# A change to a kernel

A Trainium2 kernel in Tile. Each change is traced through the code before it is run; then its result is given, and at the end why.

## The inputs

From the reference program:

~~~python
D_MODEL = 2048
BATCH = 1
SEQ = 256
DEPTH = 1
N_META = 16
BLOCK = 128
META_PAD = BLOCK - N_META
EPS = 1e-6
HEAD_DIM = 128
MIX_WIDTH = D_MODEL
POOL_WIDTH = MIX_WIDTH // 4
ML_WIDTH = (MIX_WIDTH - POOL_WIDTH) // 2
SB_WIDTH = MIX_WIDTH - POOL_WIDTH - ML_WIDTH
ML_HEADS = ML_WIDTH // HEAD_DIM
ML_DV = HEAD_DIM
ML_DQK = HEAD_DIM // 2
ML_QK_WIDTH = ML_HEADS * ML_DQK
ML_CONV = 4
SB_HEADS = SB_WIDTH // HEAD_DIM
SB_DH = HEAD_DIM
POOL_WINDOWS = (2, 4, 8, 16)
POOL_GROUPS = len(POOL_WINDOWS)
POOL_CH = POOL_WIDTH // POOL_GROUPS
FFN_HIDDEN = -(-(8 * D_MODEL) // (3 * 256)) * 256
IN_SIZES = (ML_QK_WIDTH, ML_QK_WIDTH, ML_WIDTH, ML_WIDTH, ML_HEADS, ML_HEADS,
            SB_WIDTH, SB_WIDTH, SB_WIDTH, POOL_WIDTH)
IN_WIDTH = sum(IN_SIZES)
kernel_name = "hymba_mlstm_stickbreak_pool_hybrid"
_drawn_inputs = setup_inputs
def setup_inputs(seed: int = 0) -> dict:
    key = jax.random.key(seed)
    ks = jax.random.split(key, 16)
    f32 = jnp.float32
    nrm = lambda k, shape, s: jax.random.normal(k, shape, f32) * s
    gain = lambda k: 1.0 + nrm(k, (DEPTH, D_MODEL), 0.02)
    fg_b = jnp.tile(jnp.linspace(3.0, 6.0, ML_HEADS, dtype=f32)[None, :], (DEPTH, 1)) + nrm(ks[5], (DEPTH, ML_HEADS), 0.1)
    return {
        'x': nrm(ks[0], (BATCH, SEQ, D_MODEL), 1.0),
        'meta_tokens': nrm(ks[1], (N_META, D_MODEL), 1.0),
        'w_in': nrm(ks[2], (DEPTH, D_MODEL, IN_WIDTH), D_MODEL ** -0.5),
        'ml_conv_w': nrm(ks[3], (DEPTH, ML_CONV, 2 * ML_QK_WIDTH), ML_CONV ** -0.5),
        'ml_igate_b': nrm(ks[4], (DEPTH, ML_HEADS), 0.1),
        'ml_fgate_b': fg_b,
        'pool_w': nrm(ks[6], (DEPTH, POOL_GROUPS, POOL_CH, POOL_CH), POOL_CH ** -0.5),
        'pool_scale': 1.0 + nrm(ks[7], (DEPTH, POOL_GROUPS, POOL_CH), 0.02),
        'w_out': nrm(ks[8], (DEPTH, MIX_WIDTH, D_MODEL), MIX_WIDTH ** -0.5),
        'g_mix_pre': gain(ks[9]),
        'g_mix_post': gain(ks[10]),
        'g_ffn_pre': gain(ks[11]),
        'g_ffn_post': gain(ks[12]),
        'w_gate_up': nrm(ks[13], (DEPTH, D_MODEL, 2 * FFN_HIDDEN), D_MODEL ** -0.5),
        'w_down': nrm(ks[14], (DEPTH, FFN_HIDDEN, D_MODEL), FFN_HIDDEN ** -0.5),
    }
def setup_inputs(seed=0):
    import zlib
    import numpy as np
    out = dict(_drawn_inputs(seed))
    spreads = {}
    factors = {'ml_igate_b': 64.0,
     'pool_scale': 4.75,
     'g_mix_pre': 2.711,
     'g_mix_post': 3.476,
     'g_ffn_pre': 3.502,
     'g_ffn_post': 18.044}
    for name, (base, spread) in spreads.items():
        noise = np.random.default_rng([zlib.crc32(name.encode()), seed]).standard_normal(out[name].shape)
        drawn = base * np.exp(spread * noise) if base else spread * noise
        out[name] = __import__('jax').numpy.asarray(drawn.astype(out[name].dtype))
    for name, factor in factors.items():
        out[name] = (out[name] * factor).astype(out[name].dtype)
    return out
~~~

## The kernel

This version passes the check below.

~~~python
import math
from collections import deque
from contextlib import ExitStack
import concourse.bass as bass
import concourse.tile as tile
from concourse import mybir
from concourse.masks import make_identity
from concourse._compat import with_exitstack
F32 = mybir.dt.float32
F32R = mybir.dt.float32r
BF16 = mybir.dt.bfloat16
AF = mybir.ActivationFunctionType
ALU = mybir.AluOpType
AX = mybir.AxisListType
PSUM = bass.MemoryType.PSUM
P = 128
D = 2048
KT = D // P
NMETA = 16
NT = 256
T = NMETA + NT
HID = 5632
NF = HID // P
EPS = 1e-6
NH = 6
WINDOWS = (2, 4, 8, 16)
OQ, OK, OV, OO, OG, OSQ, OSK, OSV, OP = 0, 384, 768, 1536, 2304, 2316, 3084, 3852, 4620
MB = 1024
KEEP = 0
NEG = -1.0e30
BIG = 3.0e38
@with_exitstack
def tile_hybrid_layer(
    ctx: ExitStack,
    tc: tile.TileContext,
    x: bass.AP,
    meta: bass.AP,
    w_in: bass.AP,
    conv_w: bass.AP,
    ig_b: bass.AP,
    fg_b: bass.AP,
    pool_w: bass.AP,
    pool_scale: bass.AP,
    w_out: bass.AP,
    g_mix_pre: bass.AP,
    g_mix_post: bass.AP,
    g_ffn_pre: bass.AP,
    g_ffn_post: bass.AP,
    w_gu: bass.AP,
    w_down: bass.AP,
    out: bass.AP,
):
    nc = tc.nc
    vec, act, pe, pool, sp = nc.vector, nc.scalar, nc.tensor, nc.gpsimd, nc.sync
    cst = ctx.enter_context(tc.tile_pool(name="cst", bufs=1))
    rawp = ctx.enter_context(tc.tile_pool(name="rawp", bufs=1, side="right"))
    wp = ctx.enter_context(tc.tile_pool(name="wp", bufs=1))
    dr = ctx.enter_context(tc.tile_pool(name="dr", bufs=1, space=bass.MemoryType.DRAM))
    big = ctx.enter_context(tc.tile_pool(name="big", bufs=1))
    psa = ctx.enter_context(tc.tile_pool(name="psa", bufs=1, space=PSUM))
    psm = ctx.enter_context(tc.tile_pool(name="psm", bufs=4, space=PSUM))
    uid = [0]
    def nm(s):
        uid[0] += 1
        return f"{s}_{uid[0]}"
    def acc(i):
        return psa.tile([P, 512], F32, tag=f"acc{i}", name=nm("acc"))
    def mx():
        return psm.tile([P, 512], F32, tag="mx", name=nm("mx"))
    RAWB, HILOB = 3, 4
    def load(view, nk, w):
        raw = rawp.tile([P, 2 * MB], F32, tag="raw", name=nm("raw"), bufs=RAWB)
        r = raw[:, : nk * w].rearrange("p (k c) -> p k c", c=w)
        sp.dma_start(out=r, in_=view)
        return r
    def split(r, nk, w, where=None):
        hi = (where or wp).tile([P, MB], F32R, tag="hi", name=nm("hi"), bufs=HILOB)
        lo = (where or wp).tile([P, MB], F32R, tag="lo", name=nm("lo"), bufs=HILOB)
        h = hi[:, : nk * w].rearrange("p (k c) -> p k c", c=w)
        l = lo[:, : nk * w].rearrange("p (k c) -> p k c", c=w)
        act.copy(out=h, in_=r)
        vec.tensor_tensor(out=l, in0=r, in1=h.bitcast(F32), op=ALU.subtract)
        return h, l
    def mm3(o, wh, wl, xh, xl, start, stop, **kw):
        pe.matmul(o, lhsT=wh, rhs=xh, start=start, stop=False, **kw)
        pe.matmul(o, lhsT=wh, rhs=xl, start=False, stop=False, **kw)
        pe.matmul(o, lhsT=wl, rhs=xh, start=False, stop=stop, **kw)
    ident = cst.tile([P, P], F32, name="ident")
    make_identity(nc, ident)
    ones = cst.tile([P, P], F32, name="ones")
    vec.memset(ones, 1.0)
    neghalf = cst.tile([P, 4], F32, name="neghalf")
    vec.memset(neghalf, -0.5)
    act.preload_act_table_set("natural_log_exp_and_others")
    def inv_rms(dst, ss, n):
        vec.tensor_scalar(out=ss, in0=ss, scalar1=1.0 / D, scalar2=EPS, op0=ALU.mult, op1=ALU.add)
        pool.tensor_tensor(out=dst, in0=ss, in1=neghalf[: ss.shape[0], :n], op=ALU.pow)
    xhi = big.tile([P, KT * T], F32R, tag="xhi", name="xhi").rearrange("p (k t) -> p k t", t=T)
    xlo = big.tile([P, KT * T], F32R, tag="xlo", name="xlo").rearrange("p (k t) -> p k t", t=T)
    mixst = ExitStack()
    mp = mixst.enter_context(tc.tile_pool(name="mp", bufs=1))
    wk = mixst.enter_context(tc.tile_pool(name="wk", bufs=1))
    xin = big.tile([P, 2, D], F32, tag="mixhi", name="xin")
    mt = mp.tile([P, D], F32, tag="mt", name="mt")[:NMETA, :]
    x_v = x.rearrange("o (i p) d -> p (o i) d", p=P)
    row0 = wk.tile([P, 928], F32, tag="slot1", name="row0", bufs=1)[:16, :P]
    rows = wk.tile([P, 928], F32, tag="slot0", name="rows", bufs=1)[:44, :P]
    igb = mp.tile([NH, 1], F32, name="igb")
    fgb = mp.tile([38, 1], F32, name="fgb")
    pw = mp.tile([P, 4, P], F32, name="pw")
    def win_view(k0, nk, c0, w):
        return w_in[0, k0 * P : (k0 + nk) * P, c0 : c0 + w].rearrange("(k p) c -> p k c", p=P)
    def load_x(a, b):
        sp.dma_start(out=xin[:, :, a * P : b * P], in_=x_v[:, :, a * P : b * P])
    chunks = {}
    def load0(a, b):
        chunks[a] = load(win_view(a, b - a, OG, 396), b - a, 396)
    sp.dma_start(out=row0, in_=g_mix_pre.rearrange("o (a b) -> (o a) b", b=P))
    load_x(0, 2)
    sp.dma_start(out=mt, in_=meta)
    load0(0, 2)
    load_x(2, 4)
    load0(2, 4)
    load_x(4, 8)
    load0(4, 8)
    load_x(8, 12)
    load_x(12, 16)
    pool.dma_start(out=rows[0:16, :], in_=g_ffn_pre.rearrange("o (a b) -> (o a) b", b=P))
    pool.dma_start(out=rows[16:20, :], in_=pool_scale.rearrange("o g c -> (o g) c"))
    pool.dma_start(out=rows[20:44, :], in_=conv_w.rearrange("o k (a b) -> (o k a) b", b=P))
    pool.dma_start(out=igb, in_=ig_b.rearrange("o h -> h o"))
    pool.dma_start(out=fgb[32:38, :], in_=fg_b.rearrange("o h -> h o"))
    pool.dma_start(out=pw, in_=pool_w[0].rearrange("g c d -> c g d"))
    tri = mp.tile([P, P], F32, name="tri")
    pool.memset(tri, 1.0)
    pool.affine_select(out=tri, in_=tri, compare_op=ALU.is_ge, fill=0.0, base=0,
                       pattern=[[-1, P]], channel_multiplier=1)
    SEG = ((0, 256, 0, NMETA), (256, 400, 112, 0), (400, 416, 240, 0))
    sbm = mp.tile([P, 416], F32, name="sbm")
    mlm = mp.tile([P, 416], F32, name="mlm")
    pool.memset(sbm, 0.0)
    pool.memset(mlm, 0.0)
    for a, b, _, base in SEG:
        pool.affine_select(out=sbm[:, a:b], in_=sbm[:, a:b], compare_op=ALU.is_gt, fill=NEG, base=base,
                           pattern=[[1, b - a]], channel_multiplier=-1)
        pool.affine_select(out=mlm[:, a:b], in_=mlm[:, a:b], compare_op=ALU.is_ge, fill=BIG, base=base,
                           pattern=[[1, b - a]], channel_multiplier=-1)
    gw = big.tile([P, 2, KT, 64], F32R, tag="mixlo", name="gw")
    pool.memset(gw.bitcast(F32), 0.0)
    cols = cst.tile([P, 44], F32, name="cols")
    gmc = cst.tile([P, 16], F32, name="gmc")
    pc = mx()
    for _ in range(8):
        pe.matmul(pc[:, :P], lhsT=ones, rhs=ones, start=True, stop=True)
    pe.transpose(pc[:, :16], row0, ident[:16, :16])
    vec.tensor_copy(out=gmc, in_=pc[:, :16])
    C_GF, C_PS, C_CW = 0, 16, 20
    def other_cols():
        pc = mx()
        pe.transpose(pc[:, :44], rows, ident[:44, :44])
        vec.tensor_copy(out=cols, in_=pc[:, :44])
    ssx = mp.tile([P, 3, 4], F32, name="ssx")
    vec.memset(ssx, 0.0)
    def x_squares():
        for c in range(4):
            cs = slice(c * 512, (c + 1) * 512)
            for i, (src, n) in enumerate(((xin[:, 0, cs], P), (xin[:, 1, cs], P), (mt[:, cs], NMETA))):
                jk = wk.tile([P, 512], BF16, tag="jk", name=nm("jk"), bufs=1)
                act.activation(jk[:n], src, AF.Square, accum_out=ssx[:n, i, c : c + 1])
    def x_trans(k):
        pt = mx()
        ks = slice(k * P, (k + 1) * P)
        pe.transpose(pt[:, 0:NMETA], mt[:, ks], ident[:NMETA, :NMETA])
        pe.transpose(pt[:, NMETA : NMETA + P], xin[:, 0, ks], ident)
        pe.transpose(pt[:, NMETA + P : T], xin[:, 1, ks], ident)
        g = gmc[:, k : k + 1]
        act.activation(xhi[:, k, :], pt[:, :T], AF.Identity, scale=g)
        vec.scalar_tensor_tensor(out=xlo[:, k, :], in0=pt[:, :T], scalar=g, in1=xhi[:, k, :].bitcast(F32),
                                 op0=ALU.mult, op1=ALU.subtract)
    rb = mp.tile([P, T], F32, name="rb")
    def x_norm():
        s1 = mp.tile([P, 3], F32, name="s1")
        vec.tensor_reduce(out=s1, in_=ssx, axis=AX.X, op=ALU.add)
        r1 = mp.tile([P, 3], F32, name="r1")
        inv_rms(r1, s1, 3)
        pr = mx()
        for j, (a, b) in enumerate(((NMETA, NMETA + P), (NMETA + P, T), (0, NMETA))):
            n = b - a
            dg = itile(P)
            vec.tensor_scalar(out=dg[:n, :n], in0=ident[:n, :n], scalar1=r1[:n, j : j + 1], scalar2=None, op0=ALU.mult)
            pe.matmul(pr[:, a:b], lhsT=ones[:n, :], rhs=dg[:n, :n], start=True, stop=True)
        vec.tensor_copy(out=rb, in_=pr[:, :T])
    sbq = [mp.tile([P, NT], F32, name=f"sbq{h}") for h in range(NH)]
    sbk = [mp.tile([P, 3 * P], F32, name=f"sbk{h}") for h in range(NH)]
    sbv = [mp.tile([P, 3, P], F32, name=f"sbv{h}") for h in range(NH)]
    mlq = [mp.tile([P, NT], F32, name=f"mlq{h}") for h in range(NH)]
    mlk = [mp.tile([P, 3 * P], F32, name=f"mlk{h}") for h in range(3)]
    mlv = [mp.tile([P, 3, P], F32, name=f"mlv{h}") for h in range(NH)]
    sig = []
    ready = set()
    def sig_tile():
        if not sig:
            sig.append(mp.tile([P, D], F32, tag="mt", name="sig"))
        return sig[0]
    def mlo_of(h):
        return sig_tile()[:, h * NT : (h + 1) * NT]
    for kk in sbk + mlk:
        pool.memset(kk[:, T:], 0.0)
    for qq in mlq:
        pool.memset(qq, 0.0)
    for vv in sbv + mlv:
        pool.memset(vv[:, 2, :], 0.0)
    mixt = {}
    def mix_tiles():
        if not mixt:
            for s in ("hi", "lo"):
                mixt[s] = big.tile([P, KT * NT], F32R, tag=f"mix{s}", name=f"mix{s}").rearrange(
                    "p (k t) -> p k t", t=NT)
        return mixt["hi"], mixt["lo"]
    def slot_tile(i):
        return wk.tile([P, 928], F32, tag=f"slot{i}", name=nm("slot"), bufs=1)
    def itile(w=T):
        return wk.tile([P, T + 4], F32, tag="im", name=nm("im"), bufs=4)[:, :w]
    M_r = mp.tile([NH, 2, T], F32, name="M_r")
    M_d = dr.tile([NH, 2, NT], F32, name="M_d")
    ucol = mp.tile([P, 3, NH], F32, name="ucol")
    pool.memset(ucol, 0.0)
    def gates(pg):
        f = itile()
        e = itile()
        ig = itile()
        b = itile()
        F = slice(32, 38)
        vec.tensor_tensor(out=f[F], in0=pg[F, :T], in1=rb[F], op=ALU.mult)
        vec.tensor_scalar(out=f[F], in0=f[F], scalar1=fgb[F], scalar2=None, op0=ALU.add)
        act.activation(e[F], f[F], AF.Abs)
        act.activation(e[F], e[F], AF.Exp, scale=-1.0)
        act.activation(e[F], e[F], AF.Ln, bias=1.0)
        vec.scalar_tensor_tensor(out=f[F], in0=f[F], scalar=0.0, in1=e[F], op0=ALU.min, op1=ALU.subtract)
        act.copy(out=b[:NH], in_=f[F])
        vec.tensor_tensor(out=ig[:NH], in0=pg[:NH, :T], in1=rb[:NH], op=ALU.mult)
        vec.tensor_scalar(out=ig[:NH], in0=ig[:NH], scalar1=igb, scalar2=None, op0=ALU.add)
        cb = itile()
        vec.tensor_tensor_scan(out=cb[:NH], data0=b[:NH], data1=b[:NH], initial=0.0, op0=ALU.add, op1=ALU.bypass)
        u = sig_tile()[:NH, NH * NT : NH * NT + T]
        vec.tensor_tensor(out=u, in0=ig[:NH], in1=cb[:NH], op=ALU.subtract)
        vec.tensor_tensor_scan(out=M_r[:, 0, :], data0=u, data1=u, initial=0.0, op0=ALU.max, op1=ALU.bypass)
        vec.tensor_tensor(out=cb[:NH], in0=M_r[:, 0, :], in1=cb[:NH], op=ALU.add)
        act.activation(M_r[:, 1, :], cb[:NH], AF.Exp, scale=-1.0)
        pool.dma_start(out=M_d, in_=M_r[:, :, NMETA:])
        yield
        pu = mx()
        for j, (a, n) in enumerate(((0, P), (P, P), (2 * P, NMETA))):
            pe.transpose(pu[:n, j * 8 : j * 8 + NH], u[:, a : a + n], ident[:NH, :NH])
        for j, n in enumerate((P, P, NMETA)):
            vec.tensor_copy(out=ucol[:n, j, :], in_=pu[:n, j * 8 : j * 8 + NH])
    def vals(vt, dst):
        pv = mx()
        pe.transpose(pv[:, 0:P], vt[:, 0:P], ident)
        pe.transpose(pv[:, P : 2 * P], vt[:, P : 2 * P], ident)
        pe.transpose(pv[:NMETA, 2 * P : 3 * P], vt[:, 2 * P : T], ident)
        act.copy(out=dst[:, 0:2, :], in_=pv[:, 0 : 2 * P].rearrange("p (a b) -> p a b", b=P))
        vec.tensor_copy(out=dst[:NMETA, 2, :], in_=pv[:NMETA, 2 * P : 3 * P])
        yield
    def scores(k, q):
        pz = mx()
        pe.matmul(pz[:, 0:256], lhsT=k[:, 0:P], rhs=q, start=True, stop=True)
        pe.matmul(pz[:, 256:400], lhsT=k[:, P : 2 * P], rhs=q[:, 112:256], start=True, stop=True)
        pe.matmul(pz[:, 400:416], lhsT=k[:, 2 * P : 3 * P], rhs=q[:, 240:256], start=True, stop=True)
        return pz
    def weighted(po, v, w, start=True):
        pe.matmul(po, lhsT=v(0), rhs=w[:, 0:256], start=start, stop=False, skip_group_check=True)
        pe.matmul(po[:, 112:256], lhsT=v(1), rhs=w[:, 256:400], start=False, stop=False, skip_group_check=True)
        pe.matmul(po[:, 240:256], lhsT=v(2), rhs=w[:, 400:416], start=False, stop=True, skip_group_check=True)
    def stick(h, w):
        mhi, mlo_ = mix_tiles()
        pz = scores(sbk[h], sbq[h])
        zm, s = w[:, 0:416], w[:, 416:832]
        vec.tensor_tensor(out=zm, in0=pz[:, :416], in1=sbm, op=ALU.add)
        act.activation(s, zm, AF.Abs)
        act.activation(s, s, AF.Exp, scale=-1.0)
        act.activation(s, s, AF.Ln, bias=1.0)
        vec.scalar_tensor_tensor(out=s, in0=zm, scalar=0.0, in1=s, op0=ALU.max, op1=ALU.add)
        yield
        pr = mx()
        pe.matmul(pr[:, 0:416], lhsT=tri, rhs=s, start=True, stop=False, skip_group_check=True)
        pe.matmul(pr[:, 112:256], lhsT=ones, rhs=s[:, 256:400], start=False, stop=False, skip_group_check=True)
        pe.matmul(pr[:, 112:400].rearrange("p (a b) -> p a b", b=144)[:, :, 128:144], lhsT=ones,
                  rhs=s[:, 400:416].unsqueeze(1).broadcast_to([P, 2, 16]), start=False, stop=True, skip_group_check=True)
        vec.tensor_tensor(out=zm, in0=zm, in1=pr[:, :416], op=ALU.subtract)
        act.activation(zm, zm, AF.Exp)
        yield
        po = mx()
        v = sbv[h]
        weighted(po[:, :NT], lambda j: v[:, j, :], zm)
        act.copy(out=mhi[:, NH + h, :], in_=po[:, :NT])
        vec.tensor_tensor(out=mlo_[:, NH + h, :], in0=po[:, :NT], in1=mhi[:, NH + h, :].bitcast(F32), op=ALU.subtract)
        ready.add(NH + h)
    def conv(xp, cb, isk):
        t0 = 0 if isk else NMETA
        n = T - t0
        def w(k):
            c = C_CW + k * NH + cb
            return cols[:, c : c + 1]
        y = itile(n)
        e = itile(n)
        act.activation(y, xp[:, t0 : t0 + n], AF.Copy, scale=w(0))
        for k in range(1, 4):
            vec.scalar_tensor_tensor(out=y, in0=xp[:, t0 + k : t0 + k + n], scalar=w(k), in1=y,
                                     op0=ALU.mult, op1=ALU.add)
        act.activation(e, y, AF.Exp, scale=-1.0)
        act.activation(e, e, AF.Copy, bias=1.0)
        vec.reciprocal(out=e, in_=e)
        if isk:
            vec.scalar_tensor_tensor(out=mlk[cb - 3][:, :T], in0=y, scalar=0.125, in1=e, op0=ALU.mult, op1=ALU.mult)
        else:
            for j in range(2):
                hs = slice(64 * j, 64 * j + 64)
                vec.tensor_tensor(out=mlq[2 * cb + j][hs], in0=y[hs], in1=e[hs], op=ALU.mult)
        yield
    def mlstm(h, w):
        mhi, mlo_ = mix_tiles()
        pb = w[:, 416:928].rearrange("p (a t) -> p a t", t=NT)
        pool.dma_start(out=pb, in_=M_d[h : h + 1].broadcast_to([P, 2, NT]))
        yield
        dn, em = pb[:, 0, :], pb[:, 1, :]
        e = w[:, 0:416]
        for j, (a, b, t0, _) in enumerate(SEG):
            vec.scalar_tensor_tensor(out=e[:, a:b], in0=pb[:, 0, t0:NT], scalar=ucol[:, j, h : h + 1], in1=mlm[:, a:b],
                                     op0=ALU.subtract, op1=ALU.max)
        act.activation(e, e, AF.Exp, scale=-1.0)
        pz = scores(mlk[h // 2], mlq[h])
        vec.tensor_tensor(out=e, in0=pz[:, :416], in1=e, op=ALU.mult)
        act.copy(out=dn[:, 0:112], in_=e[:, 0:112])
        vec.tensor_tensor(out=dn[:, 112:256], in0=e[:, 112:256], in1=e[:, 256:400], op=ALU.add)
        vec.tensor_tensor(out=dn[:, 240:256], in0=dn[:, 240:256], in1=e[:, 400:416], op=ALU.add)
        yield
        pn = mx()
        v = mlv[h]
        weighted(pn[:, 0:NT], lambda j: v[:, j, :], e)
        pe.matmul(pn[:, NT : 2 * NT], lhsT=ones, rhs=dn, start=False, stop=True, skip_group_check=True)
        act.activation(dn, pn[:, NT : 2 * NT], AF.Abs)
        vec.tensor_tensor(out=dn, in0=dn, in1=em, op=ALU.max)
        vec.reciprocal(out=dn, in_=dn)
        vec.tensor_tensor(out=dn, in0=pn[:, 0:NT], in1=dn, op=ALU.mult)
        yield
        vec.tensor_tensor(out=dn, in0=dn, in1=mlo_of(h), op=ALU.mult)
        act.copy(out=mhi[:, h, :], in_=dn)
        vec.tensor_tensor(out=mlo_[:, h, :], in0=dn, in1=mhi[:, h, :].bitcast(F32), op=ALU.subtract)
        ready.add(h)
    def sigmoid(so):
        act.activation(so, so, AF.Exp, scale=-1.0)
        act.activation(so, so, AF.Copy, bias=1.0)
        vec.reciprocal(out=so, in_=so)
        yield
    def pooling_sums(g, u):
        pair = [itile(), itile()]
        s, n, lo = u, 1, first("pool", g)
        while n < WINDOWS[g]:
            s2 = pair[0] if s is not pair[0] else pair[1]
            lo += n
            vec.tensor_tensor(out=s2[:, lo:T], in0=s[:, lo:T], in1=s[:, lo - n : T - n], op=ALU.add)
            s, n = s2, 2 * n
        y = wk.tile([P, T + 4], F32, tag="vt", name=nm("y"), bufs=4)[:, :NT]
        vec.scalar_tensor_tensor(out=y, in0=s[:, NMETA:T], scalar=1.0 / WINDOWS[g], in1=u[:, NMETA:T],
                                 op0=ALU.mult, op1=ALU.subtract)
        quick.append([clock[0] + PLAG, pooling(g, y), None])
    def pooling(g, y):
        mhi, mlo_ = mix_tiles()
        pp = mx()
        pe.matmul(pp[:, :NT], lhsT=pw[:, g, :], rhs=y, start=True, stop=True)
        sc = cols[:, C_PS + g : C_PS + g + 1]
        act.activation(mhi[:, 12 + g, :], pp[:, :NT], AF.Identity, scale=sc)
        vec.scalar_tensor_tensor(out=mlo_[:, 12 + g, :], in0=pp[:, :NT], scalar=sc,
                                 in1=mhi[:, 12 + g, :].bitcast(F32), op0=ALU.mult, op1=ALU.subtract)
        ready.add(12 + g)
        yield
    quick, active, queue = [], [], deque()
    clock, spaced = [0], [0]
    LAG, SLOTS, HP, PLAG, VLAG = 8, 3, 1, 10, 5
    free = deque(range(SLOTS))
    def step(entries):
        for ent in entries:
            if ent[0] <= clock[0]:
                entries.remove(ent)
                with tc.high_priority(offset=HP):
                    more = next(ent[1], ent) is not ent
                if more:
                    ent[0] = clock[0] + LAG
                    entries.append(ent)
                elif ent[2] is not None:
                    free.append(ent[2])
                return True
        return False
    def tick():
        clock[0] += 1
        while queue and len(active) < SLOTS:
            fn, h = queue.popleft()
            sl = free.popleft()
            active.append([0, fn(h, slot_tile(sl)), sl])
        if not step(quick):
            step(active)
    seen = [0] * NH
    def ml_ready(i):
        seen[i] += 1
        if seen[i] == 2:
            queue.append((mlstm, i))
    QS = 1.0 / math.sqrt(128.0)
    def evac(kind, i, pt):
        r = slice(NMETA, T)
        if kind == "sbq":
            vec.scalar_tensor_tensor(out=sbq[i], in0=pt[:, :NT], scalar=QS, in1=rb[:, r], op0=ALU.mult, op1=ALU.mult)
        elif kind == "sbk":
            vec.tensor_tensor(out=sbk[i][:, :T], in0=pt[:, :T], in1=rb, op=ALU.mult)
        elif kind in ("sbv", "v"):
            vt = wk.tile([P, T + 4], F32, tag="vt", name=nm("vt"), bufs=4)[:, :T]
            vec.tensor_tensor(out=vt, in0=pt[:, :T], in1=rb, op=ALU.mult)
            quick.append([clock[0] + VLAG, vals(vt, (sbv if kind == "sbv" else mlv)[i]), None])
            if kind == "sbv":
                queue.append((stick, i))
            else:
                ml_ready(i)
        elif kind in ("q", "k"):
            xp = wk.tile([P, T + 4], F32, tag="vt", name=nm("xp"), bufs=4)[:, : T + 3]
            f = first(kind, i)
            if f == 0:
                vec.memset(xp[:, 0:3], 0.0)
            vec.tensor_tensor(out=xp[:, 3 + f : T + 3], in0=pt[:, : T - f], in1=rb[:, f:], op=ALU.mult)
            spaced[0] = max(clock[0] + 1, spaced[0] + 5)
            quick.append([spaced[0], conv(xp, i + (3 if kind == "k" else 0), kind == "k"), None])
        elif kind == "o":
            so = mlo_of(i)
            vec.tensor_tensor(out=so, in0=pt[:, :NT], in1=rb[:, r], op=ALU.mult)
            spaced[0] = max(clock[0] + 1, spaced[0] + 4)
            quick.append([spaced[0], sigmoid(so), None])
            ml_ready(i)
        elif kind == "pool":
            u = itile()
            f = first(kind, i)
            vec.tensor_tensor(out=u[:, f:], in0=pt[:, : T - f], in1=rb[:, f:], op=ALU.mult)
            pooling_sums(i, u)
    base = {"sbq": OSQ, "sbk": OSK, "sbv": OSV, "q": OQ, "k": OK, "v": OV, "o": OO, "pool": OP}
    plan = [
        "sbq0 sbq1 sbq2",
        "q0 q1 sbq3 sbq4",
        "q2 k0 sbq5 sbk0",
        "k1 k2 sbk1 sbk2",
        "sbk3 sbk4 sbk5",
        "sbv0 sbv1 sbv2 sbv3",
        "sbv4 sbv5 o0 o1",
        "o2 o3 o4 o5",
        "v0 v1 v2 v3",
        "v4 v5 pool0",
        "pool1 pool2 pool3",
    ]
    groups = [[(t[:-1], int(t[-1])) for t in line.split()] for line in plan]
    def first(kind, i):
        if kind in ("sbq", "o"):
            return NMETA
        if kind == "q":
            return NMETA - 4
        if kind == "pool":
            return NMETA - WINDOWS[i]
        return 0
    def load_group(ka, kb, blocks):
        nb = len(blocks)
        starts = [base[kind] + P * i for kind, i in blocks]
        raw = rawp.tile([P, 2 * MB], F32, tag="raw", name=nm("raw"), bufs=RAWB)
        r = raw[:, : (kb - ka) * nb * P].rearrange("p (k c) -> p k c", c=nb * P)
        j = 0
        while j < nb:
            e = j + 1
            while e < nb and starts[e] == starts[e - 1] + P:
                e += 1
            sp.dma_start(out=r[:, :, j * P : e * P], in_=win_view(ka, kb - ka, starts[j], (e - j) * P))
            j = e
        return r
    for gi, blocks in enumerate(groups):
        nb = len(blocks)
        w = P * nb
        accs = [acc(b) for b in range(nb)]
        pg = acc(3) if gi == 0 else None
        if gi == 0:
            spans = [(0, 2), (2, 4), (4, 8), (8, 12), (12, 16)]
        else:
            spans = [(4 * c, 4 * c + 4) for c in range(4)]
        for ka, kb in spans:
            if gi == 0:
                for k in range(0 if ka == 0 else kb, min(KT, 2 * kb if kb < 4 else kb + 4)):
                    x_trans(k)
                if ka == 8:
                    x_squares()
                    other_cols()
                r = chunks[ka] if ka in chunks else load(win_view(ka, kb - ka, OG, 396), kb - ka, 396)
            else:
                r = load_group(ka, kb, blocks)
            subs = []
            for k0 in range(ka, kb, 2):
                rs = r[:, k0 - ka : k0 - ka + 2]
                if gi == 0:
                    gsrc = rs[:, :, 0:12].rearrange("p k (a b) -> p k a b", a=2)
                    dst = [gw[:, j, k0 : k0 + 2, :].rearrange("p k (a b) -> p k a b", a=2)[:, :, :, 0:6]
                           for j in range(2)]
                    for a in range(2):
                        act.copy(out=dst[0][:, :, a], in_=gsrc[:, :, a])
                        vec.tensor_tensor(out=dst[1][:, :, a], in0=gsrc[:, :, a], in1=dst[0][:, :, a].bitcast(F32),
                                          op=ALU.subtract)
                    rs = rs[:, :, 12:]
                subs.append((k0, split(rs, 2, w)))
            last = kb == KT
            passes = [subs] if last else [[s] for s in subs]
            for ss in passes:
                for b, (kind, i) in enumerate(blocks):
                    ts = slice(first(kind, i), T)
                    n = T - ts.start
                    for k0, (h, l) in ss:
                        for kk in range(2):
                            k = k0 + kk
                            bs = slice(b * P, (b + 1) * P)
                            mm3(accs[b][:, :n], h[:, kk, bs], l[:, kk, bs], xhi[:, k, ts], xlo[:, k, ts],
                                k == 0, k == KT - 1)
                        tick()
                    if last:
                        if gi == 0 and b == 0:
                            x_norm()
                        evac(kind, i, accs[b])
                if gi == 0:
                    for k0, _ in ss:
                        for k in (k0, k0 + 1):
                            mm3(pg[:38, :T], gw[:, 0, k, 0:38], gw[:, 1, k, 0:38], xhi[:, k, :], xlo[:, k, :],
                                k == 0, k == KT - 1)
                    if last:
                        quick.append([0, gates(pg), None])
    mhi, mlo_ = mix_tiles()
    def ktile_product(wview, nk, half, accs, lhs, on_block, ticks=False, before_tail=None, after=None):
        def three(k, i, j, h, l):
            lh, ll = lhs(k, i)
            o, js = accs[i][j], slice(j * 512, (j + 1) * 512)
            pe.matmul(o, lhsT=lh, rhs=h[:, 0, js], start=k == 0, stop=False)
            pe.matmul(o, lhsT=lh, rhs=l[:, 0, js], start=False, stop=False)
            pe.matmul(o, lhsT=ll, rhs=h[:, 0, js], start=False, stop=k == nk - 1)
        pend = []
        for ci in range(0, nk, 2):
            r = load(wview(ci, half), 2, 1024)
            for kk in range(2):
                pend.append((ci + kk, split(r[:, kk : kk + 1], 1, 1024)))
            if ci + 4 < nk:
                for k, (h, l) in pend:
                    for i in range(2):
                        for j in range(2):
                            three(k, i, j, h, l)
                        if ticks:
                            tick()
                pend = []
            if after:
                after()
        if before_tail:
            before_tail()
        for i in range(2):
            for j in range(2):
                for k, (h, l) in pend:
                    three(k, i, j, h, l)
                on_block(i, j)
    mixorder = [NH + h for h in range(NH)] + [0, 1, 2, 3, 12, 13, 14, 15, 4, 5]
    def wout_view(ci, half):
        k0 = mixorder[ci]
        return w_out[0, k0 * P : (k0 + 2) * P, half * 1024 : (half + 1) * 1024].rearrange("(k p) c -> p k c", p=P)
    def lhs_mix(k, i):
        kk = mixorder[k]
        while kk not in ready:
            tick()
        ts = slice(i * P, (i + 1) * P)
        return mhi[:, kk, ts], mlo_[:, kk, ts]
    def post_evac(accs, i, cb, yt, gt, ss):
        j = cb % 2
        cs = slice(cb * 512, (cb + 1) * 512)
        jk = fp.tile([P, 512], BF16, tag="jk", name=nm("jk"))
        act.activation(jk, accs[i][j], AF.Square, accum_out=ss[:, i, cb : cb + 1])
        if cb == 2:
            vec.tensor_reduce(out=pre[:, i : i + 1], in_=ss[:, i, 0:3], axis=AX.X, op=ALU.add)
            vec.tensor_scalar(out=pre[:, i : i + 1], in0=pre[:, i : i + 1], scalar1=1.0 / D, scalar2=EPS,
                              op0=ALU.mult, op1=ALU.add)
        if cb == 3:
            ms = fp.tile([P, 1], F32, tag="s1", name=nm("ms"), bufs=2)
            vec.scalar_tensor_tensor(out=ms, in0=ss[:, i, 3:4], scalar=1.0 / D, in1=pre[:, i : i + 1],
                                     op0=ALU.mult, op1=ALU.add)
            pool.tensor_tensor(out=rr[:, 0, i : i + 1], in0=ms, in1=neghalf[:, :1], op=ALU.pow)
        vec.tensor_tensor(out=yt[:, i, cs], in0=accs[i][j], in1=gt[:, cs], op=ALU.mult)
    held = []
    flat = [acc(b) for b in range(4)]
    accs0 = [flat[0:2], flat[2:4]]
    ktile_product(wout_view, KT, 0, accs0, lhs_mix, lambda i, j: held.append((i, j)), ticks=True)
    assert not queue and not active and not quick
    mixst.close()
    fp = ctx.enter_context(tc.tile_pool(name="fp", bufs=1, side="right"))
    ft = ctx.enter_context(tc.tile_pool(name="ft", bufs=1, side="right"))
    exst = ExitStack()
    ex = exst.enter_context(tc.tile_pool(name="ex", bufs=4))
    yp = exst.enter_context(tc.tile_pool(name="yp", bufs=1))
    h2 = fp.tile([P, 2, D], F32, name="h2")
    gpost = yp.tile([P, D], F32, name="gmp")
    act.dma_start(out=gpost, in_=g_mix_post.broadcast_to([P, D]))
    act.dma_start(out=h2, in_=x_v)
    yg = yp.tile([P, 2, D], F32, name="yg")
    ssy = fp.tile([P, 2, 4], F32, name="ssy")
    ss2 = fp.tile([P, 2, 4], F32, name="ss2")
    rr = fp.tile([P, 2, 2], F32, name="rr")
    pre = fp.tile([P, 2], F32, name="pre")
    for i, j in held:
        post_evac(accs0, i, j, yg, gpost, ssy)
    flat = [mx() for _ in range(4)]
    accs1 = [flat[0:2], flat[2:4]]
    x2hi = big.tile([P, KT * T], F32R, tag="xhi", name="x2hi")[:, : KT * NT].rearrange("p (k t) -> p k t", t=NT)
    x2lo = big.tile([P, KT * T], F32R, tag="xlo", name="x2lo")[:, : KT * NT].rearrange("p (k t) -> p k t", t=NT)
    def gu_view(k0, c0):
        return w_gu[0, k0 * P : (k0 + 4) * P, c0 : c0 + 512].rearrange("(k p) c -> p k c", p=P)
    def norm2():
        for i in range(2):
            for cb in range(4):
                jk = fp.tile([P, 512], BF16, tag="jk", name=nm("jk"))
                act.activation(jk, h2[:, i, cb * 512 : (cb + 1) * 512], AF.Square, accum_out=ss2[:, i, cb : cb + 1])
            s1 = fp.tile([P, 1], F32, tag="s1", name=nm("s1"), bufs=2)
            vec.tensor_reduce(out=s1, in_=ss2[:, i, :], axis=AX.X, op=ALU.add)
            inv_rms(rr[:, 1, i : i + 1], s1, 1)
    def gu_load(c, gi, s, where=None):
        r = load(gu_view(c * 4, s * HID + gi * 512), 4, 512)
        return [(c * 4 + 2 * j, split(r[:, 2 * j : 2 * j + 2], 2, 512, where)) for j in range(2)]
    def gu_part(banks, s, i, subs):
        ts = slice(i * P, (i + 1) * P)
        for k0, (h, l) in subs:
            for kk in range(2):
                k = k0 + kk
                o = banks[s][i]
                pe.matmul(o, lhsT=x2hi[:, k, ts], rhs=h[:, kk, :], start=k == 0, stop=False)
                pe.matmul(o, lhsT=x2hi[:, k, ts], rhs=l[:, kk, :], start=False, stop=False)
                pe.matmul(o, lhsT=x2lo[:, k, ts], rhs=h[:, kk, :], start=False, stop=k == KT - 1)
    def gu_evac(banks, i, hg):
        sc = rr[:, 1, i : i + 1]
        g = hg[:, i, :]
        act.activation(g, banks[0][i], AF.Silu, scale=sc)
        vec.scalar_tensor_tensor(out=g, in0=banks[1][i], scalar=sc, in1=g, op0=ALU.mult, op1=ALU.mult)
    hidden = ([], [])
    def hidden_tile(pool_, nk, **kw):
        for s in range(2):
            tag = {"tag": kw["tag"][s]} if kw else {}
            q = pool_.tile([P, nk, NT], F32R, name=f"hid{s}_{nk}", **tag)
            hidden[s].extend(q[:, k : k + 4] for k in range(0, nk - 3, 4))
    def hidden_split(gi):
        act.copy(out=hidden[0][gi], in_=turned(gi))
        vec.tensor_tensor(out=hidden[1][gi], in0=turned(gi), in1=hidden[0][gi].bitcast(F32), op=ALU.subtract)
    def hidden_out(gi, hg):
        if gi == 0:
            hidden_tile(big, 16, tag=("mixhi", "mixlo"))
        src = hg.rearrange("p i (b j s) -> p i b j s", j=4, s=32)
        dst = turned(gi).rearrange("p b (i a r) -> p i b a r", i=2, r=32)
        for j in range(4):
            for a in range(4):
                vec.transpose(out=dst[32 * j : 32 * j + 32, :, :, a, :], in_=src[32 * a : 32 * a + 32, :, :, j, :])
            if j % 2:
                yield
        if gi < 7:
            hidden_split(gi)
        yield
    def hidden_rest():
        yield from later
        hidden_tile(big, 17, tag=("xhi", "xlo"))
        for gi in range(7, 11):
            hidden_split(gi)
            yield
    fg_split, later = {}, iter(())
    fg_banks = []
    def four(gi):
        f = [mx() for _ in range(4)] if gi % 2 == 0 else [acc(b) for b in range(4)]
        return [f[0:2], f[2:4]]
    def fg_begin():
        fg_banks.extend(four(0))
        for s in range(2):
            gu_part(fg_banks, s, 0, fg_split[s])
    def fg_rest():
        for s in range(2):
            gu_part(fg_banks, s, 1, fg_split[s])
        norm2()
        exst.close()
    def done(i, j):
        if i == 1 and j == 1:
            fg_begin()
        with tc.high_priority():
            finish_mix(i, j)
    def finish_mix(i, j):
        post_evac(accs1, i, 2 + j, yg, gpost, ssy)
        if j == 0:
            return
        ts = slice(i * P, (i + 1) * P)
        for cb in range(4):
            pt = acc(cb)
            if i == 1 and cb == 0:
                for _ in range(KEEP):
                    pe.matmul(pt[:, :P], lhsT=ones, rhs=ones, start=True, stop=True)
            step = 256 if cb == 0 else 512
            for c0 in range(cb * 512, cb * 512 + 512, step):
                cs = slice(c0, c0 + step)
                vec.scalar_tensor_tensor(out=h2[:, i, cs], in0=yg[:, i, cs], scalar=rr[:, 0, i : i + 1],
                                         in1=h2[:, i, cs], op0=ALU.mult, op1=ALU.add)
            for j in range(4):
                k = cb * 4 + j
                pe.transpose(pt[:, j * P : (j + 1) * P], h2[:, i, k * P : (k + 1) * P], ident)
            for j in range(4):
                k = cb * 4 + j
                g = cols[:, C_GF + k : C_GF + k + 1]
                act.activation(x2hi[:, k, ts], pt[:, j * P : (j + 1) * P], AF.Identity, scale=g)
                vec.scalar_tensor_tensor(out=x2lo[:, k, ts], in0=pt[:, j * P : (j + 1) * P], scalar=g,
                                         in1=x2hi[:, k, ts].bitcast(F32), op0=ALU.mult, op1=ALU.subtract)
    ktile_product(wout_view, KT, 1, accs1, lhs_mix, done, before_tail=lambda: fg_split.update((s, gu_load(0, 0, s, ex)) for s in range(2)))
    fg_rest()
    hp = ctx.enter_context(tc.tile_pool(name="hp", bufs=1))
    hx = ctx.enter_context(tc.tile_pool(name="hx", bufs=1))
    turn = hx.tile([P, 4, 4, NT], F32, tag="turn", name="turn")
    def turned(gi):
        return turn[:, (gi + 1) % 4]
    for gi in range(11):
        banks = fg_banks if gi == 0 else four(gi)
        hg = ft.tile([P, 2, 512], F32, tag="hg", name=nm("hg"))
        for c in range(1 if gi == 0 else 0, 4):
            for s in range(2):
                subs = gu_load(c, gi, s)
                if c == 3:
                    for i in range(2):
                        gu_part(banks, s, i, subs)
                        if s == 1:
                            gu_evac(banks, i, hg)
                else:
                    for sub in subs:
                        for i in range(2):
                            gu_part(banks, s, i, [sub])
            next(later, None)
        if gi == 4:
            hidden_tile(hp, 12)
        later = hidden_out(gi, hg)
    rest = hidden_rest()
    gpost2 = hx.tile([P, D], F32, name="gfp")
    pool.dma_start(out=gpost2, in_=g_ffn_post.broadcast_to([P, D]))
    ssz = fp.tile([P, 2, 4], F32, name="ssz")
    def wd_view(ci, half):
        return w_down[0, ci * P : (ci + 2) * P, half * 1024 : (half + 1) * 1024].rearrange("(k p) c -> p k c", p=P)
    yg2 = []
    def yg2_tile():
        yg2.append(hx.tile([P, 2, D], F32, tag="turn", name="yg2"))
    out_v = out.rearrange("o (i p) d -> p (o i) d", p=P)
    for half in range(2):
        flat = [acc(b) for b in range(4)] if half == 0 else [mx() for _ in range(4)]
        accs = [flat[0:2], flat[2:4]]
        def lhs_h(k, i):
            ts = slice(i * P, (i + 1) * P)
            return hidden[0][k // 4][:, k % 4, ts], hidden[1][k // 4][:, k % 4, ts]
        def done2(i, j, half=half, accs=accs):
            with tc.high_priority():
                finish_ffn(i, j, half, accs)
        def finish_ffn(i, j, half, accs):
            post_evac(accs, i, 2 * half + j, yg2[0], gpost2, ssz)
            if half == 0 or j == 0:
                return
            for c0, c1 in ((0, 640), (640, 1280), (1280, 1792), (1792, 2048)):
                cs = slice(c0, c1)
                vec.scalar_tensor_tensor(out=yg2[0][:, i, cs], in0=yg2[0][:, i, cs], scalar=rr[:, 0, i : i + 1],
                                         in1=h2[:, i, cs], op0=ALU.mult, op1=ALU.add)
                sp.dma_start(out=out_v[:, i, cs], in_=yg2[0][:, i, cs])
        if half == 0:
            ktile_product(wd_view, NF, half, accs, lhs_h, done2, before_tail=yg2_tile, after=lambda: next(rest, None))
        else:
            ktile_product(wd_view, NF, half, accs, lhs_h, done2)
_INS = ['x', 'meta_tokens', 'w_in', 'ml_conv_w', 'ml_igate_b', 'ml_fgate_b', 'pool_w', 'pool_scale', 'w_out',
        'g_mix_pre', 'g_mix_post', 'g_ffn_pre', 'g_ffn_post', 'w_gate_up', 'w_down']
_OUTS = [((1, 256, 2048), 'float32')]
def kernel(**inputs):
    import numpy as _np
    import concourse.bacc as _bacc
    import concourse.tile as _tile
    from concourse import mybir as _mybir
    from concourse.bass_utils import run_bass_kernel_spmd as _run
    nc = _bacc.Bacc("TRN2", target_bir_lowering=False, num_devices=1)
    arrays, args = {}, []
    for name in _INS:
        a = _np.ascontiguousarray(inputs[name])
        arrays[f"in_{name}_dram"] = a
        args.append(nc.dram_tensor(f"in_{name}_dram", a.shape, _mybir.dt.from_np(a.dtype), kind="ExternalInput").ap())
    for i, (shape, dtype) in enumerate(_OUTS):
        dt = _mybir.dt.from_np(_np.dtype(dtype))
        args.append(nc.dram_tensor(f"out_{i}_dram", shape, dt, kind="ExternalOutput").ap())
    with _tile.TileContext(nc) as tc:
        tile_hybrid_layer(tc, *args)
    r = _run(nc, [arrays], core_ids=[0])
    got = tuple(r.results[0][f"out_{i}_dram"] for i in range(len(_OUTS)))
    return got[0]
~~~

## The check

Each version is built for the chip and then run in the instruction-level simulator with its race detector on. The run must end, and the outputs must be finite and agree with the reference within bounds. A version can fail by a data race, a semaphore race, a deadlock, NaN or inf, wrong values, a read of memory that it has not written, or a refusal by the build. The simulator fills memory that was never written with NaN and refuses most reads of bytes that still belong to an earlier tile. Tile gives a tile its slot at its first write; tiles of one tag take their slots in the order in which the code first writes them, while other ready work may be reordered; a deadlock over slots is found when the kernel is built. The race detector takes semaphore waits and drains, with what follows from them, as order. Queue order serves between TensorE's matmuls and transposes, except in the row-tile case below; on another engine it does not order a compute instruction's write after an earlier compute instruction's read, whatever the distance. It also counts as data races, when nothing orders them, two engines on one PSUM bank and 32-partition quadrant, reads included; two matmuls from different row tiles of one tiling mode into one bank and quadrant; and two Pool instructions in which different Q7 cores both read or both write the same 16 partitions, the cores being counted from each operand's start partition. A wait on an engine's compute instruction covers its earlier compute instructions. Most reads of SBUF or PSUM bytes last written under another tensor's name are refused, padding included.

## Change 1, to the kernel above

~~~diff
--- before.py
+++ after.py
@@ -68,10 +68,10 @@
     def mx():
         return psm.tile([P, 512], F32, tag="mx", name=nm("mx"))
     RAWB, HILOB = 3, 4
-    def load(view, nk, w):
+    def load(view, nk, w, q=sp):
         raw = rawp.tile([P, 2 * MB], F32, tag="raw", name=nm("raw"), bufs=RAWB)
         r = raw[:, : nk * w].rearrange("p (k c) -> p k c", c=w)
-        sp.dma_start(out=r, in_=view)
+        q.dma_start(out=r, in_=view)
         return r
     def split(r, nk, w, where=None):
         hi = (where or wp).tile([P, MB], F32R, tag="hi", name=nm("hi"), bufs=HILOB)
@@ -91,7 +91,6 @@
     vec.memset(ones, 1.0)
     neghalf = cst.tile([P, 4], F32, name="neghalf")
     vec.memset(neghalf, -0.5)
-    act.preload_act_table_set("natural_log_exp_and_others")
     def inv_rms(dst, ss, n):
         vec.tensor_scalar(out=ss, in0=ss, scalar1=1.0 / D, scalar2=EPS, op0=ALU.mult, op1=ALU.add)
         pool.tensor_tensor(out=dst, in0=ss, in1=neghalf[: ss.shape[0], :n], op=ALU.pow)
@@ -103,6 +102,7 @@
     xin = big.tile([P, 2, D], F32, tag="mixhi", name="xin")
     mt = mp.tile([P, D], F32, tag="mt", name="mt")[:NMETA, :]
     x_v = x.rearrange("o (i p) d -> p (o i) d", p=P)
+    mt8 = wk.tile([P, 928], F32, tag="slot2", name="mt8", bufs=1)[:, : 2 * P].rearrange("p (h c) -> p h c", c=P)
     row0 = wk.tile([P, 928], F32, tag="slot1", name="row0", bufs=1)[:16, :P]
     rows = wk.tile([P, 928], F32, tag="slot0", name="rows", bufs=1)[:44, :P]
     igb = mp.tile([NH, 1], F32, name="igb")
@@ -113,24 +113,27 @@
     def load_x(a, b):
         sp.dma_start(out=xin[:, :, a * P : b * P], in_=x_v[:, :, a * P : b * P])
     chunks = {}
-    def load0(a, b):
-        chunks[a] = load(win_view(a, b - a, OG, 396), b - a, 396)
+    def load0(a, b, q=sp):
+        chunks[a] = load(win_view(a, b - a, OG, 396), b - a, 396, q)
+    load_x(0, 2)
+    load0(0, 2, act)
     sp.dma_start(out=row0, in_=g_mix_pre.rearrange("o (a b) -> (o a) b", b=P))
-    load_x(0, 2)
-    sp.dma_start(out=mt, in_=meta)
-    load0(0, 2)
     load_x(2, 4)
     load0(2, 4)
     load_x(4, 8)
     load0(4, 8)
+    for h in range(2):
+        sp.dma_start(out=mt8[:, h, :], in_=meta[:, h * 1024 : (h + 1) * 1024].rearrange("t (k c) -> k t c", c=P))
     load_x(8, 12)
     load_x(12, 16)
+    sp.dma_start(out=mt, in_=meta)
     pool.dma_start(out=rows[0:16, :], in_=g_ffn_pre.rearrange("o (a b) -> (o a) b", b=P))
     pool.dma_start(out=rows[16:20, :], in_=pool_scale.rearrange("o g c -> (o g) c"))
     pool.dma_start(out=rows[20:44, :], in_=conv_w.rearrange("o k (a b) -> (o k a) b", b=P))
     pool.dma_start(out=igb, in_=ig_b.rearrange("o h -> h o"))
     pool.dma_start(out=fgb[32:38, :], in_=fg_b.rearrange("o h -> h o"))
     pool.dma_start(out=pw, in_=pool_w[0].rearrange("g c d -> c g d"))
+    act.preload_act_table_set("natural_log_exp_and_others")
     tri = mp.tile([P, P], F32, name="tri")
     pool.memset(tri, 1.0)
     pool.affine_select(out=tri, in_=tri, compare_op=ALU.is_ge, fill=0.0, base=0,
@@ -145,12 +148,12 @@
                            pattern=[[1, b - a]], channel_multiplier=-1)
         pool.affine_select(out=mlm[:, a:b], in_=mlm[:, a:b], compare_op=ALU.is_ge, fill=BIG, base=base,
                            pattern=[[1, b - a]], channel_multiplier=-1)
-    gw = big.tile([P, 2, KT, 64], F32R, tag="mixlo", name="gw")
+    gw = big.tile([P, KT, P], F32R, tag="mixlo", name="gw")
     pool.memset(gw.bitcast(F32), 0.0)
     cols = cst.tile([P, 44], F32, name="cols")
     gmc = cst.tile([P, 16], F32, name="gmc")
     pc = mx()
-    for _ in range(8):
+    for _ in range(11):
         pe.matmul(pc[:, :P], lhsT=ones, rhs=ones, start=True, stop=True)
     pe.transpose(pc[:, :16], row0, ident[:16, :16])
     vec.tensor_copy(out=gmc, in_=pc[:, :16])
@@ -159,24 +162,32 @@
         pc = mx()
         pe.transpose(pc[:, :44], rows, ident[:44, :44])
         vec.tensor_copy(out=cols, in_=pc[:, :44])
-    ssx = mp.tile([P, 3, 4], F32, name="ssx")
+    ssx = mp.tile([P, 3, 2], F32, name="ssx")
     vec.memset(ssx, 0.0)
     def x_squares():
-        for c in range(4):
-            cs = slice(c * 512, (c + 1) * 512)
+        for c in range(2):
+            cs = slice(c * 1024, (c + 1) * 1024)
             for i, (src, n) in enumerate(((xin[:, 0, cs], P), (xin[:, 1, cs], P), (mt[:, cs], NMETA))):
-                jk = wk.tile([P, 512], BF16, tag="jk", name=nm("jk"), bufs=1)
+                jk = wk.tile([P, 1024], BF16, tag="slot0", name=nm("jk"), bufs=1)
                 act.activation(jk[:n], src, AF.Square, accum_out=ssx[:n, i, c : c + 1])
     def x_trans(k):
         pt = mx()
         ks = slice(k * P, (k + 1) * P)
-        pe.transpose(pt[:, 0:NMETA], mt[:, ks], ident[:NMETA, :NMETA])
-        pe.transpose(pt[:, NMETA : NMETA + P], xin[:, 0, ks], ident)
-        pe.transpose(pt[:, NMETA + P : T], xin[:, 1, ks], ident)
+        pe.transpose(pt[:, 0:P], xin[:, 0, ks], ident)
+        pe.transpose(pt[:, P : 2 * P], xin[:, 1, ks], ident)
         g = gmc[:, k : k + 1]
-        act.activation(xhi[:, k, :], pt[:, :T], AF.Identity, scale=g)
-        vec.scalar_tensor_tensor(out=xlo[:, k, :], in0=pt[:, :T], scalar=g, in1=xhi[:, k, :].bitcast(F32),
+        act.activation(xhi[:, k, NMETA:], pt[:, :NT], AF.Identity, scale=g)
+        vec.scalar_tensor_tensor(out=xlo[:, k, NMETA:], in0=pt[:, :NT], scalar=g, in1=xhi[:, k, NMETA:].bitcast(F32),
                                  op0=ALU.mult, op1=ALU.subtract)
+    def meta_trans():
+        pt = mx()
+        for h in range(2):
+            pe.transpose(pt[:, h * P : (h + 1) * P], mt8[:, h, :], ident)
+        mg = itile(NT).rearrange("p (k t) -> p k t", t=NMETA)
+        vec.tensor_tensor(out=mg, in0=pt[:, : 2 * P].rearrange("p (k t) -> p k t", t=NMETA),
+                          in1=gmc.unsqueeze(2).broadcast_to([P, KT, NMETA]), op=ALU.mult)
+        vec.tensor_copy(out=xhi[:, :, 0:NMETA], in_=mg)
+        vec.tensor_tensor(out=xlo[:, :, 0:NMETA], in0=mg, in1=xhi[:, :, 0:NMETA].bitcast(F32), op=ALU.subtract)
     rb = mp.tile([P, T], F32, name="rb")
     def x_norm():
         s1 = mp.tile([P, 3], F32, name="s1")
@@ -231,14 +242,18 @@
         ig = itile()
         b = itile()
         F = slice(32, 38)
-        vec.tensor_tensor(out=f[F], in0=pg[F, :T], in1=rb[F], op=ALU.mult)
+        act.copy(out=e[F], in_=pg[96:102, :T])
+        act.copy(out=ig[:NH], in_=pg[64:70, :T])
+        vec.tensor_tensor(out=f[F], in0=pg[F, :T], in1=e[F], op=ALU.add)
+        vec.tensor_tensor(out=f[F], in0=f[F], in1=rb[F], op=ALU.mult)
         vec.tensor_scalar(out=f[F], in0=f[F], scalar1=fgb[F], scalar2=None, op0=ALU.add)
         act.activation(e[F], f[F], AF.Abs)
         act.activation(e[F], e[F], AF.Exp, scale=-1.0)
         act.activation(e[F], e[F], AF.Ln, bias=1.0)
         vec.scalar_tensor_tensor(out=f[F], in0=f[F], scalar=0.0, in1=e[F], op0=ALU.min, op1=ALU.subtract)
         act.copy(out=b[:NH], in_=f[F])
-        vec.tensor_tensor(out=ig[:NH], in0=pg[:NH, :T], in1=rb[:NH], op=ALU.mult)
+        vec.tensor_tensor(out=ig[:NH], in0=pg[:NH, :T], in1=ig[:NH], op=ALU.add)
+        vec.tensor_tensor(out=ig[:NH], in0=ig[:NH], in1=rb[:NH], op=ALU.mult)
         vec.tensor_scalar(out=ig[:NH], in0=ig[:NH], scalar1=igb, scalar2=None, op0=ALU.add)
         cb = itile()
         vec.tensor_tensor_scan(out=cb[:NH], data0=b[:NH], data1=b[:NH], initial=0.0, op0=ALU.add, op1=ALU.bypass)
@@ -488,9 +503,11 @@
             if gi == 0:
                 for k in range(0 if ka == 0 else kb, min(KT, 2 * kb if kb < 4 else kb + 4)):
                     x_trans(k)
+                if ka == 2:
+                    meta_trans()
                 if ka == 8:
+                    other_cols()
                     x_squares()
-                    other_cols()
                 r = chunks[ka] if ka in chunks else load(win_view(ka, kb - ka, OG, 396), kb - ka, 396)
             else:
                 r = load_group(ka, kb, blocks)
@@ -498,13 +515,11 @@
             for k0 in range(ka, kb, 2):
                 rs = r[:, k0 - ka : k0 - ka + 2]
                 if gi == 0:
-                    gsrc = rs[:, :, 0:12].rearrange("p k (a b) -> p k a b", a=2)
-                    dst = [gw[:, j, k0 : k0 + 2, :].rearrange("p k (a b) -> p k a b", a=2)[:, :, :, 0:6]
-                           for j in range(2)]
-                    for a in range(2):
-                        act.copy(out=dst[0][:, :, a], in_=gsrc[:, :, a])
-                        vec.tensor_tensor(out=dst[1][:, :, a], in0=gsrc[:, :, a], in1=dst[0][:, :, a].bitcast(F32),
-                                          op=ALU.subtract)
+                    if k0 == ka:
+                        gsrc = r[:, :, 0:12].rearrange("p k (a b) -> p k a b", a=2)
+                        dst = gw[:, ka:kb, :].rearrange("p k (s a b) -> p k s a b", s=2, a=2)[:, :, :, :, 0:6]
+                        vec.tensor_copy(out=dst[:, :, 0], in_=gsrc)
+                        vec.tensor_tensor(out=dst[:, :, 1], in0=gsrc, in1=dst[:, :, 0].bitcast(F32), op=ALU.subtract)
                     rs = rs[:, :, 12:]
                 subs.append((k0, split(rs, 2, w)))
             last = kb == KT
@@ -527,8 +542,8 @@
                 if gi == 0:
                     for k0, _ in ss:
                         for k in (k0, k0 + 1):
-                            mm3(pg[:38, :T], gw[:, 0, k, 0:38], gw[:, 1, k, 0:38], xhi[:, k, :], xlo[:, k, :],
-                                k == 0, k == KT - 1)
+                            pe.matmul(pg[:102, :T], lhsT=gw[:, k, 0:102], rhs=xhi[:, k, :], start=k == 0, stop=False)
+                            pe.matmul(pg[:102, :T], lhsT=gw[:, k, 0:102], rhs=xlo[:, k, :], start=False, stop=k == KT - 1)
                     if last:
                         quick.append([0, gates(pg), None])
     mhi, mlo_ = mix_tiles()
~~~

### Trace

1. Hunks in order.
- `load`/`load0` gain a queue argument; chunk 0 is issued from `act`.
- The table preload moves below the Pool DMAs.
- New `mt8` `[P, 2, 128]`, tag `slot2`, filled by two SP DMAs; `mt` loads last.
- `gw` becomes `[P, KT, 128]` (tag `mixlo`); warm-up goes from 8 to 11 matmuls.
- `ssx` becomes `[P,3,2]`; `jk` becomes `[P,1024]` BF16 on tag `slot0`.
- `x_trans(k)` writes only `xhi/xlo[:, k, NMETA:]`; new `meta_trans` writes `[:, :, 0:NMETA]`.
- `gates` adds rows 64:70 and 96:102 of `pg`.
- Group 0 loop: `meta_trans()` at `ka == 2`; `other_cols` before `x_squares`; `gw` filled once per span; two matmuls into `pg[:102, :T]` (acc3).

2. Who writes `xhi[:, k, 0:16]` before the first read? The old `x_trans` wrote `xhi[:, k, :]` whole. Now it writes `xhi[:, k, NMETA:]`, columns 16..271. The only writers of columns 0..15 are `vec.tensor_copy(out=xhi[:, :, 0:NMETA], in_=mg)` and the `xlo` subtract, both in `meta_trans`, called under `if ka == 2`.

3. Group 0 by hand, `spans = [(0, 2), (2, 4), (4, 8), (8, 12), (12, 16)]`.
- ka=0, kb=2: `range(0, min(16, 4))`, so x_trans(0..3). No `meta_trans`. `subs` holds k0=0. `last` is false.
- The blocks are sbq0..2, with `first` = 16, so `ts = slice(16, 272)` and `mm3` reads `xhi[:, k, 16:]` for k=0,1. Those bytes come from x_trans.
- Still in this span: `if gi == 0: for k0, _ in ss: for k in (k0, k0 + 1):` issues `pe.matmul(pg[:102, :T], lhsT=gw[:, k, 0:102], rhs=xhi[:, k, :], ...)` and the same with `xlo[:, k, :]`. For k=0 and 1 the moving operand spans all 272 columns, 0..15 included.
- ka=2, kb=4: `range(4, min(16, 8))`, x_trans(4..7), and only now `meta_trans()`.
- ka=4: x_trans(8..11). ka=8: x_trans(12..15). ka=12: `range(16, 16)` is empty.

4. Is the k=0 gate matmul deferred past `meta_trans`? The gate block is inside `for ss in passes`, inside the span loop, with no test on `ka`. It is traced during span (0,2), before `meta_trans` is traced. Tile derives its dependencies from the traced access history, so the four matmuls (k=0,1; hi and lo) come as readers first, and the `meta_trans` writes over `xhi[:, 0:2, 0:16]` follow as write-after-read and wait for them. The order is thus fixed the wrong way round on every schedule.

5. What do those bytes hold? `xhi` and `xlo` are the first tiles of tags `xhi` and `xlo` in `big`. No memset touches them, and no DMA. Bytes 0..63 (k=0) and 1088..1151 (k=1) of each partition are never written when the matmul reads them. The first such read is `rhs=xhi[:, 0, :]` with `start=True`. If the run went on, NaN would enter `pg[:102, 0:16]`, then `ig`, `b`, the scan `cb` and `M_r`. For k ≥ 2 the matmuls are traced after `meta_trans`, which covers all 16 values of k at once, so only k=0,1 are affected.

6. Could the build refuse first? New operands:
- `gsrc` is `[P, k, 2, 6]` and `dst[:, :, s]` is `[P, k, 2, 6]`: three free dims, matching shapes. With `(s a b)` = 2·2·32, hi igate sits at columns 0..5, hi fgate at 32..37, lo igate at 64..69, lo fgate at 96..101, all inside `0:102`.
- `vec.tensor_copy` into an F32R tile replaces `act.copy`. The Trainium skill does not say whether VectorE rounds such a write as ScalarE does. The following subtract reads back the stored hi value, so hi + lo as stored still equals the source; the precision of the products is left open.
- The matmul output `pg[:102, :T]` starts at partition 0 and is 272 fp32 columns, within one bank.
- In `gates`, `in0=pg[F]` with `in1=e[F]` has one PSUM tensor input only. The Trainium skill, "PSUM — Partial Sum Buffer", allows VectorE at most one such input. The SBUF pairs `f[F]`, `rb[F]` both start at 32, and `ig[:NH]`, `rb[:NH]` both at 0.
- `act.copy(out=e[F], in_=pg[96:102])` moves from quadrant start 96 to 32, and the other from 64 to 0. Both are single-input with quadrant-aligned starts.

7. PSUM conflicts in `gates`. ScalarE reads acc3 in quadrants 3 and 2; VectorE reads quadrants 1 and 0. Each VectorE add consumes the result of one copy (`e[F]`, `ig[:NH]`), and the quadrants differ, so no pair shares bank and quadrant.

8. The `mt8` DMA. The source `meta[:, h*1024:(h+1)*1024]` rearranged `k t c` is `[8, 16, 128]`; the destination is `[128, 128]`. The element counts agree at 16384, runs of 128 are contiguous, and partition = k·16 + t. The lines that match unequal shapes in `dma_start` are not printed. Assuming flat order, the transpose gives `pt[c, h*128 + k*16 + t]`, which `(k t)` with t=16 reads as global k = 8h + k, matching `gmc[:, k]`. `mg = itile(256)` fits the 276-wide tile, and `itile` is defined by the time of the call.

9. Slot tags. `slot0`: `rows` is written by the Pool DMAs and released after the transpose in `other_cols`, now traced before `x_squares`; the six `jk` tiles (2048 bytes, under 3712) then take the slot in turn. The swap is what avoids a slot cycle. `slot2`: `mt8` is released after the two transposes in span (2,4); the next `slot2` tile comes with `stick` in group 5. Tag `im` with 4 buffers: `mg` is released after its two reads, before the `dg` tiles. Space shrinks slightly: tag `jk` in `wk` is gone, and `gw` is 8192 bytes as before.

10. Norm statistics. `ssx[:n, i, c]` for c=0,1 covers 2×1024 columns; the memset zeroes meta rows 16..127; `tensor_reduce` sums the last axis into `[P,3]`. `mt` is still loaded before `x_squares` reads it, and `sig` takes tag `mt` afterwards. The first ScalarE activation (`x_trans(0)`) is traced after the moved preload.

11. Weighing. One fault is certain on every schedule: the gate matmuls for k=0 and k=1 read `xhi[:, k, 0:16]` and `xlo[:, k, 0:16]` before `meta_trans` writes them, and nothing earlier writes those bytes. It occurs in the first span of the first group, ahead of any later effect. NaN in the gates would be its consequence, ranked below the read itself. A build refusal of the `mt8` DMA shape rests on unprinted lines and ranks as possible only. The forecast is a failure by a read of never-written SBUF.

Verdict before the run: it reads memory that it has not written, or goes out of bounds (chance of passing: 3 in 100).

### Result

The version read memory that it had not written, or went out of bounds.

~~~text
RuntimeError: Attempt to read data for sbuf tensor xhi_84 (id: 9) accessed memory that's partially uninitialized
~~~

## Trying a fix

Steps 3 to 5 found it: `xhi_84` in the message is the tile named `xhi`, and k=0 and k=1 are read at columns 0 to 15. The repair must hold both gate products, `xlo` included, until `meta_trans()`; calling it earlier would discard the late meta load.

~~~diff
--- before.py
+++ after.py
@@ -542,5 +542,5 @@
                 if gi == 0:
                     for k0, _ in ss:
-                        for k in (k0, k0 + 1):
+                        for k in range(0 if ka == 2 else k0, k0 + 2 if ka else 0):
                             pe.matmul(pg[:102, :T], lhsT=gw[:, k, 0:102], rhs=xhi[:, k, :], start=k == 0, stop=False)
                             pe.matmul(pg[:102, :T], lhsT=gw[:, k, 0:102], rhs=xlo[:, k, :], start=False, stop=k == KT - 1)
~~~

Span `ka == 0` now issues no gate matmul; span `ka == 2` has only `k0 == 2` and issues k = 0 to 3 after `meta_trans()`. Each k still comes once, with `start` at 0 and `stop` at 15, and `gw` keeps its early entries. No space is added. The remaining risks are faults hidden so far: the element order of the `mt8` DMA and the precision of the VectorE writes into F32R tiles. Both seem small beside the cured read. Chance of passing: 87 in 100.

The patched version passed the check.

The run confirms the cause and shows the `mt8` and F32R lines within bounds in the simulator; the patched version was not run on a chip. The patch cures the fault, giving up only the k=0,1 gate matmuls in the first span. "would discard the late meta load" is false: `meta_trans()` under `ka == 0` would also mend it, leaving the SP load order unchanged and making those matmuls wait. "must hold" is right in that both products must follow `meta_trans()`, but they need not be moved to a later span for that.

## Why change 1 failed

Dependencies follow traced order, so a write traced after a read does not feed it; the code and the message bear this out. In the kernel before the change the gate read was covered because `x_trans` wrote `xhi[:, k, :]` whole, in the same span or an earlier one.

A chip would be harmed (not run): the code orders the reads before the writes, so stale SBUF enters `pg[:102, 0:16]` and the gate scans.

The trace in hindsight. Steps 3 to 5 decided it. Step 7 holds on recount: the ScalarE reads are in quadrants 2 and 3, the VectorE reads in quadrants 0 and 1. Step 9's claim that the swap of `other_cols` and `x_squares` is what avoids a slot cycle is unsupported: the transpose of `rows` does not depend on any `jk` tile, and no run with the old order is shown. Step 8 rested on unprinted `dma_start` shape matching and step 6 left F32R rounding by VectorE open; the patched version keeps both lines, which shows that they build and give results within bounds in the simulator, and no more. The trace named no second fault, and the run showed none.

To carry over. When a change splits the single writer of a tile into two partial writers traced at different loop trips, list every reader's column range and check that each range's writer is traced before the first read of that range; it may be in the same trip.
